# A change to a kernel

A Trainium2 kernel in raw Bass. Each change is traced through the code before it is run; then its result is given, and at the end why.

## The inputs

From the reference program:

~~~python
D_MODEL = 1024
BATCH = 1
SEQ = 1024
DEPTH = 1
DEC_BATCH = 8
DEC_SEQ = 1
PAST_LEN = 4096
PAGE_SIZE = 128
R_HEADS = 8
R_HEAD = 64
D_R = R_HEADS * R_HEAD
W_LORA = 64
A_LORA = 64
D_SHIFT = 3 * D_R + W_LORA + A_LORA
RWKV_SPLITS = (D_R, 2 * D_R, 3 * D_R, 3 * D_R + W_LORA)
RWKV_GN_EPS = 64e-5
N_HEADS = 8
N_KV = 2
HEAD_DIM = 64
D_N = N_HEADS * HEAD_DIM
D_KV = N_KV * HEAD_DIM
CMP_LEN = 32
CMP_STRIDE = 16
CMP_RATIO = CMP_LEN // CMP_STRIDE
SEL_BLOCK = 64
SEL_RATIO = SEL_BLOCK // CMP_STRIDE
N_SELECT = 16
WINDOW = 512
Q_BLOCK = 128
N_BRANCH = 3
P_DIM = 256
NORM_EPS = 1e-6
IN_SIZES = (D_SHIFT, D_R, D_N, D_KV, D_KV, D_KV, D_KV, D_KV, D_KV, N_BRANCH * N_HEADS, D_N, 2 * D_MODEL)
IN_SPLITS = tuple(int(c) for c in np.cumsum(IN_SIZES)[:-1])
D_IN = sum(IN_SIZES)
kernel_name = 'hybrid_rwkv7_nsa_decode_step'
~~~

The reference program's inputs, by name, type and shape:

~~~text
x_prompt: float32 [1, 1024, 1024]
x_sample: float32 [8, 1, 1024]
cache_k_cmp: float32 [1, 320, 128, 2, 64]
cache_v_cmp: float32 [1, 320, 128, 2, 64]
cache_k_sel: float32 [1, 320, 128, 2, 64]
cache_v_sel: float32 [1, 320, 128, 2, 64]
cache_k_win: float32 [1, 8, 512, 2, 64]
cache_v_win: float32 [1, 8, 512, 2, 64]
state_wkv: float32 [1, 8, 8, 64, 64]
state_shift: float32 [1, 8, 1664]
page_table: int32 [8, 32]
p_prompt: float32 [1, 1, 1024, 256]
p_sample: float32 [1, 8, 1, 256]
norm_g: float32 [1, 1024]
w_in: float32 [1, 1024, 6040]
rwkv_mu: float32 [1, 1664]
rwkv_w0: float32 [1, 512]
rwkv_wB: float32 [1, 64, 512]
rwkv_a0: float32 [1, 512]
rwkv_aB: float32 [1, 64, 512]
rwkv_k_k: float32 [1, 512]
rwkv_k_a: float32 [1, 512]
rwkv_r_k: float32 [1, 8, 64]
rwkv_ln_w: float32 [1, 512]
rwkv_ln_b: float32 [1, 512]
cmp_w1: float32 [1, 2, 2, 16, 64, 64]
cmp_b1: float32 [1, 2, 64]
cmp_w2: float32 [1, 2, 64, 64]
proj_r: float32 [1, 512, 1024]
proj_n: float32 [1, 512, 1024]
w_out: float32 [1, 1024, 1024]
w_pe: float32 [1, 256, 1024]
pe_norm_g: float32 [1, 1024]
w_pg: float32 [1, 1024, 1024]
final_norm_g: float32 [1024]
~~~

## The kernel

This version passes the check below. Parts that the changes do not touch are left out, as marked.

~~~python
import itertools
from contextlib import ExitStack
import concourse.bass as bass
from concourse import mybir
F32 = mybir.dt.float32
I32 = mybir.dt.int32
ALU = mybir.AluOpType
ACT = mybir.ActivationFunctionType
AX = mybir.AxisListType
P = 128
D = 1024
KC = D // P
NP = 1024
NB = 8
NT = NP // P
TT = NP + NB
CG = TT // 3
HD = 64
# ... lines 19 to 24 left out
KVW = 6 * 128 + 24
# ... lines 26 to 74 left out
def sample_step(nc, k, x, o, ctx):
# ... lines 76 to 85 left out
    in_s, vt_ps, vt_o, v_out, v_in, od, oj, sqd, root, dps, dupd, dvd = (ctx.sem(n) for n in (
# ... lines 87 to 90 left out
    one = Named()
# ... lines 92 to 118 left out
        order.eng = dve
        dve.wait_ge(v_in, 16)
        dve.wait_ge(in_s, 17 * 16)
        order(nc.vector.tensor_tensor(T, S, over_v(KK), ALU.mult))
        order(nc.vector.tensor_reduce(sa[:], T, AX.X, ALU.add))
        order(nc.vector.tensor_tensor(S, S, over_v(W), ALU.mult))
    def replaced(dve):
        order(nc.vector.tensor_tensor(T, over_k(sa[:]), over_v(BA), ALU.mult))
        order(nc.vector.tensor_tensor(S, S, T, ALU.subtract))
    def written(dve):
        order(nc.vector.tensor_tensor(T, over_k(v[:, V, :]), over_v(K), ALU.mult))
        nc.vector.tensor_tensor(S, S, T, ALU.add).then_inc(dvd, 1)
        dve.wait_ge(dvd, 1)
        order(nc.vector.tensor_tensor(T, S, over_v(R), ALU.mult))
    def read(dve):
        order(nc.vector.tensor_reduce(out[:], T, AX.X, ALU.add))
        order(nc.vector.tensor_reduce(mean[:], out[:], AX.X, ALU.add))
        order(nc.vector.tensor_scalar(mean[:], mean[:], 1.0 / HD, None, ALU.mult))
        order(nc.vector.tensor_scalar(out[:], out[:], mean[:, 0:1], None, ALU.subtract))
        order(nc.vector.tensor_tensor(sq[:], out[:], out[:], ALU.mult))
        order(nc.vector.tensor_reduce(var[:], sq[:], AX.X, ALU.add))
        nc.vector.tensor_scalar(var[:], var[:], 1.0 / HD, GN_EPS, ALU.mult, ALU.add).then_inc(sqd, 1)
    def scaled(dve):
        dve.wait_ge(root, 1)
        order(nc.vector.reciprocal(var[:], var[:]))
        order(nc.vector.scalar_tensor_tensor(out=out[:], in0=out[:], scalar=var[:, 0:1], in1=lw[:], op0=ALU.mult,
                                             op1=ALU.mult))
        for n in range(2):
            nc.vector.tensor_tensor(dup[:, n, :], out[:], lb[:], ALU.add).then_inc(dupd, 1)
    def join(dve):
        order = Order(dve, oj)
        dve.wait_ge(dps, 1)
        for q in range(2):
            h = slice(q * HD, (q + 1) * HD)
            src = k.ps[h, 6, 0:NR].rearrange("p (b t q) -> p q t b", b=NB, q=2)
            order(nc.vector.tensor_tensor(k.bon_s[h], src[:, q], k.bon_s[h], ALU.add))
        order(nc.vector.tensor_tensor(k.zgr[:, :, NP:TT], k.bon_s[:], k.zgr[:, :, NP:TT], ALU.mult))
    def root_(act):
        act.wait_ge(sqd, 1)
        nc.scalar.activation(var[:], var[:], ACT.Sqrt).then_inc(root, 1)
    def turn_back(pe):
        pe.wait_ge(dupd, 2)
        nc.tensor.transpose(k.ps[:, 6, 0:NR], dup[:].rearrange("p a n -> p (a n)"), k.ident[0:NR, 0:NR]).then_inc(dps, 1)
    def store(sp):
        sp.wait_ge(dvd, 1)
        k.stores(sp.dma_start(o.s_wkv[0].rearrange("b h i j -> (b h) i j"), S))
    one.load, one.turn, one.copy, one.spread, one.join = load, turn, copy, spread, join
    one.removed, one.replaced, one.written, one.read, one.scaled = removed, replaced, written, read, scaled
    one.copied, one.stored = vt_o, v_out
    one.root, one.turn_back, one.store = root_, turn_back, store
    return one
KV_HALF, KV_PAIRS = KVW // 2, NT // 2
# ... lines 171 to 179 stand in the diff
    sp.dma_start(k.cw1[0][:, 0:4 * KV_HALF].rearrange("p (c n) -> p c n", c=4), rows).then_inc(k.in_kv_first, 16)
def project_tokens(nc, k, x, o):
    half, quarter, nch = KV_HALF, KVW // 4, NP // 16
    slots = (0, 1, 2, 4)
    B, C, SAMPLE = 6, 7, 5
    with Stage(nc) as ctx:
        def sb(name, shape):
            return ctx.enter_context(nc.sbuf_tensor(name, shape, F32))
        w21, w12, w22 = sb("w_kv21", [P, 4, half]), sb("w_kv12", [P, 4, half]), sb("w_kv22", [P, 4, half])
        w11 = k.cw1[0][:, 0:4 * half].rearrange("p (c n) -> p c n", c=4)
        t0 = sb("w_kv_t0", [P, 4, half])
        t1 = k.cw1[1][:, 0:4 * half].rearrange("p (c n) -> p c n", c=4)
        small = sb("p_small", [P, 512])
        t2 = [k.zT[:, 12, 0:half], k.zT[:, 12, half:2 * half], k.dist_near[:, 0:half], small[:, 0:half]]
        sums = [k.cw1[1][:, 4 * half:4 * half + 512].rearrange("p (c n) -> p c n", c=4)] + [
            k.kT[:, :, i * P:(i + 1) * P] for i in (6, 7, 5)]
        pages_t = sb("pages_t", [NPAGE, NB])
        first, hid = (small[0:HD, n * 4 * NCMP:(n + 1) * 4 * NCMP].rearrange("p (a g c) -> p a g c", a=2, g=2) for n in range(2))
        in_w21, in_w12, in_w22 = ctx.sem("in_w_kv21"), ctx.sem("in_w_kv12"), ctx.sem("in_w_kv22")
        summed, copied, added, w_made, s_made = (ctx.sem(n) for n in (
            "kv_summed", "kv_copied", "kv_added", "kv_weight_sums", "kv_token_sums"))
        s_ps, s_out = ctx.sem("kv_sample_ps"), ctx.sem("kv_sample_out")
        turned, rows_a = ctx.sem("rows_turned"), ctx.sem("rows_by_act")
        in_cwa, in_cwb, in_dist, in_page = ctx.sem("in_cmp_wa"), ctx.sem("in_cmp_wb"), ctx.sem("in_dist"), ctx.sem("in_page_tabs")
        paged, pt_ps, ix_ps, rt_ps, gated, rest = (ctx.sem(n) for n in (
            "pages_float", "pages_turned", "pages_spread", "row_s_turned", "gates", "small_rows"))
        conv, fd, hd_, sd, outp, od = (ctx.sem(n) for n in (
            "cmp_conv", "cmp_first", "cmp_hidden", "cmp_silu", "cmp_out_ps", "cmp_out"))
        w1, w2 = cmp_w1_views(k, "p (a j u e) -> p a j u e", a=2), k.cw2
        one = sample_step(nc, k, x, o, ctx)
        block = ctx.enter_context(nc.Block())
        def after(name, p):
            return KV_ORDER.index((name, p)) + 1
        def copy_no(name, p):
            return KV_COPIED.index((name, p)) + 1
        def add_no(name, p):
            return KV_ADDED.index((name, p)) + 1
        def tokens(j, kh, p):
            i = 2 * p + j
            return k.xnT[:, 4 * kh:4 * kh + 4, i * P:(i + 1) * P]
        def block_out(j, h, p):
            return k.kvtok[:, 2 * p + j, h * half:(h + 1) * half]
        @block.sync
        def _(sp):
            def weights(dst, kh, h, sem):
                for c in range(0, 4, 2):
                    r = (4 * kh + c) * P
                    lo = OFF_KV + h * half
                    sp.dma_start(dst[:, c:c + 2, :], x.w_in[0, r:r + 2 * P, lo:lo + half].rearrange("(c p) n -> p c n", p=P)
                                 ).then_inc(sem, 16)
            weights(w21, 1, 0, in_w21)
            weights(w12, 0, 1, in_w12)
            weights(w22, 1, 1, in_w22)
            one.spread(sp, 0)
            one.load(sp)
# ... lines 235 to 237 left out
            one.spread(sp, 1)
# ... lines 239 to 243 left out
            one.store(sp)
            sp.wait_ge(summed, after("P6", 3))
# ... lines 246 to 248 left out
            sp.wait_ge(summed, after("P4", 3))
# ... lines 250 to 254 left out
        def _(pool):
            for p in range(KV_PAIRS):
                if p:
                    pool.wait_ge(summed, after("P5", p - 1))
                nc.gpsimd.tensor_tensor(sums[0], tokens(1, 0, p), tokens(1, 1, p), ALU.add).then_inc(s_made, 1)
                pool.wait_ge(s_made, 4 * p + 1)
                if p:
                    pool.wait_ge(summed, after("P6", p - 1))
                nc.gpsimd.tensor_tensor(sums[1], sums[0], tokens(0, 0, p), ALU.subtract).then_inc(s_made, 1)
                pool.wait_ge(s_made, 4 * p + 2)
                if p:
                    pool.wait_ge(summed, after("P3", p - 1))
                nc.gpsimd.tensor_tensor(sums[3], tokens(0, 1, p), sums[1], ALU.subtract).then_inc(s_made, 1)
                if p:
                    pool.wait_ge(summed, after("P7", p - 1))
                nc.gpsimd.tensor_tensor(sums[2], tokens(0, 0, p), tokens(1, 0, p), ALU.subtract).then_inc(s_made, 1)
        @block.tensor
        def _(pe):
            def turn_rows(i):
                j, p = i % 2, i // 2
                pe.wait_ge(added, max(add_no("P7", p), add_no("P2", p)) if j else max(add_no("P2", p), add_no("P3", p)))
                if j:
                    pe.wait_ge(copied, copy_no("P4", p))
                if i >= 2:
                    pe.wait_ge(rows_a, i - 1)
                elif i:
                    pe.wait_ge(s_out, 4)
                else:
                    pe.wait_ge(one.copied, 2)
                for n in range(4):
                    last = nc.tensor.transpose(k.ps[:, 4 + i % 2, n * P:(n + 1) * P],
                                               k.kvtok[:, i, slots[n] * P:(slots[n] + 1) * P], k.ident[:])
                last.then_inc(turned, 1)
            def product(name, p):
                left, right, bank = {"P1": (tokens(0, 0, p), w11, p), "P2": (tokens(0, 1, p), w21, C), "P5": (sums[0], t0, B),
                                     "P6": (sums[1], t1, p), "P3": (sums[3], w22, B), "P7": (sums[2], w12, p),
                                     "P4": (tokens(1, 1, p), t2, p)}[name]
                if name == "P1":
                    pe.wait_ge(k.in_kv_first, 16)
                elif name == "P2":
                    pe.wait_ge(in_w21, 32)
                    if p:
                        pe.wait_ge(added, add_no("P2", p - 1))
                elif name == "P5":
                    pe.wait_ge(w_made, 1)
                    pe.wait_ge(s_made, 4 * p + 1)
                    if p:
                        pe.wait_ge(added, add_no("P3", p - 1))
                elif name == "P6":
                    pe.wait_ge(w_made, 2)
                    pe.wait_ge(s_made, 4 * p + 2)
                    pe.wait_ge(copied, copy_no("P1", p))
                elif name == "P3":
                    pe.wait_ge(in_w22, 32)
                    pe.wait_ge(s_made, 4 * p + 3)
                    pe.wait_ge(copied, copy_no("P5", p))
                elif name == "P7":
                    pe.wait_ge(w_made, 3)
                    pe.wait_ge(s_made, 4 * p + 4)
                    pe.wait_ge(copied, copy_no("P6", p))
                else:
                    pe.wait_ge(w_made, 7)
                    pe.wait_ge(added, add_no("P7", p))
                for c in range(4):
                    last = nc.tensor.matmul(k.ps[:, bank, 0:half], left[:, c, :], right[c] if name == "P4" else right[:, c, :],
                                            start=(c == 0 and name in ("P1", "P5", "P2")), stop=(c == 3), skip_group_check=True)
                last.then_inc(summed, 1)
            def sample_rows():
                pe.wait_ge(one.copied, 2)
                pe.wait_ge(in_w12, 32)
                pe.wait_ge(in_w22, 32)
                for c in range(KC):
                    for t in range(4):
                        src = ((w11, w12), (w21, w22))[c // 4][t // 2]
                        last = nc.tensor.matmul(k.ps[32 * t:32 * t + NB, SAMPLE, 0:quarter], k.xnT[:, c, NP:TT],
                                                src[:, c % 4, t % 2 * quarter:(t % 2 + 1) * quarter], start=(c == 0),
                                                stop=(c == KC - 1))
                last.then_inc(s_ps, 1)
            for name, p in KV_ORDER:
                product(name, p)
                if (name, p) == ("P1", 0):
# ... lines 336 to 345 stand in the diff
                    nc.tensor.transpose(k.ps[0:NPAGE, 0, 0:NB], k.pages[:], k.ident[0:NB, 0:NB]).then_inc(pt_ps, 1)
                elif (name, p) == ("P4", 2):
                    pe.wait_ge(paged, 2)
                    pe.wait_ge(in_page, 16 * (1 + len(PAGE_TABLES)))
                    for hf in range(2):
# ... lines 351 to 357 stand in the diff
            pe.wait_ge(in_cwa, 16 * 9)
            pe.wait_ge(rows_a, NT)
            for j in range(16):
                if j == CW1_SPLIT:
                    pe.wait_ge(in_cwb, 16 * 8)
                for kv in range(2):
# ... lines 364 to 372 stand in the diff
                                           k.kvtok[0:NB, NT, slots[n] * P:(slots[n] + 1) * P], k.ident[0:NB, 0:NB])
            last.then_inc(rt_ps, 1)
            one.turn_back(pe)
            pe.wait_ge(sd, 1)
            for g in range(2):
                h = slice(g * HD, (g + 1) * HD)
                nc.tensor.matmul(k.ps[h, 2, 0:NCMP], w2[:, 0, :], hid[:, 0, g, :], start=True, stop=True)
                last = nc.tensor.matmul(k.ps[0:NCMP, 3, g * HD:(g + 1) * HD], hid[:, 1, g, :], w2[:, 1, :],
                                        start=True, stop=True)
            last.then_inc(outp, 1)
        @block.scalar
        def _(act):
            def copy_out(name, p):
                j, h, bank = {"P1": (0, 0, p), "P5": (1, 1, B), "P6": (0, 1, p), "P4": (1, 0, p)}[name]
                act.wait_ge(summed, after(name, p))
                nc.scalar.activation(block_out(j, h, p), k.ps[:, bank, 0:half], ACT.Copy).then_inc(copied, 1)
            def rows_out(i):
                act.wait_ge(turned, i + 1)
                nc.scalar.activation(k.kT[:, :, i * P:(i + 1) * P], k.ps[:, 4 + i % 2, :].rearrange("p (a n) -> p a n", n=P),
                                     ACT.Copy).then_inc(rows_a, 1)
            for name, p in KV_COPIED:
                copy_out(name, p)
                if (name, p) == ("P1", 0):
                    one.copy(act)
                elif (name, p) == ("P5", 1):
                    act.wait_ge(s_ps, 1)
                    act.wait_ge(one.stored, 16)
                    for t in range(4):
                        nc.scalar.activation(k.kvtok[0:NB, NT, t * quarter:(t + 1) * quarter],
# ... lines 402 to 422 stand in the diff
            nc.scalar.activation(k.kcT[:], k.ps[:, 2, 0:NCMP], ACT.Copy).then_inc(od, 1)
            nc.scalar.activation(k.vc[:], k.ps[0:NCMP, 3, 0:P], ACT.Copy).then_inc(od, 1)
        @block.vector
        def _(dve):
            def add_out(name, p):
                j, h, bank, held = {"P2": (0, 0, C, "P1"), "P3": (0, 1, B, "P6"), "P7": (1, 1, p, "P5")}[name]
                to = block_out(j, h, p)
                dve.wait_ge(summed, after(name, p))
                dve.wait_ge(copied, copy_no(held, p))
                nc.vector.tensor_tensor(to, k.ps[:, bank, 0:half], to, ALU.add).then_inc(added, 1)
            nc.vector.tensor_tensor(k.q_s[:], k.qT[:, :, NP:TT], bc(k.tab["q_unscale"][:], 2, NB), ALU.mult).then_inc(rest, 1)
            dve.wait_ge(k.in_kv_first, 16)
            dve.wait_ge(in_w12, 32)
            nc.vector.tensor_tensor(t0[:], w12[:], w11, ALU.subtract).then_inc(w_made, 1)
            dve.wait_ge(in_w22, 32)
            dve.wait_ge(w_made, 1)
            nc.vector.tensor_tensor(t1, w22[:], t0[:], ALU.subtract).then_inc(w_made, 1)
            dve.wait_ge(s_ps, 1)
            nc.vector.tensor_tensor(w12[:], w22[:], w12[:], ALU.subtract).then_inc(w_made, 1)
            dve.wait_ge(in_w21, 32)
            dve.wait_ge(w_made, 3)
            for c in range(4):
                nc.vector.tensor_tensor(t2[c], w21[:, c, :], t1[:, c, :], ALU.subtract).then_inc(w_made, 1)
            add_out("P2", 0)
            dve.wait_ge(in_page, 16 * (1 + len(PAGE_TABLES)))
            nc.vector.tensor_copy(k.pages[:], k.pages_i[:]).then_inc(paged, 1)
            add_out("P3", 0)
            add_out("P7", 0)
            add_out("P2", 1)
            one.removed(dve)
            add_out("P3", 1)
            add_out("P7", 1)
            add_out("P2", 2)
            one.replaced(dve)
# ... lines 457 to 464 stand in the diff
                                               k.tab["mod8"][:, 0:1], ALU.mult, ALU.add)
            last.then_inc(rest, 1)
            add_out("P3", 3)
            add_out("P7", 3)
            add_out("P2", 3)
            one.read(dve)
            one.scaled(dve)
            dve.wait_ge(fd, 2)
            for kv in range(2):
                nc.vector.tensor_tensor(hid[:, kv, :, :], k.ps[HD:P, 0:2, kv * nch + 1:(kv + 1) * nch],
                                        first[:, kv, :, :], ALU.add).then_inc(hd_, 1)
            dve.wait_ge(rt_ps, 1)
            nc.vector.tensor_copy(k.rowT_s[:], k.ps[:, 4, 0:4 * NB].rearrange("p (a b) -> p a b", b=NB)).then_inc(rest, 1)
            one.join(dve)
            dve.wait_ge(gated, 2)
            nc.vector.tensor_scalar(k.gates[:, 0, 0:8], k.gates[:, 0, 0:8], k.tab["seen"][:, 0:1], None, ALU.mult).then_inc(rest, 1)
def shape_tables():
    import numpy as np
    p = np.arange(P)
    r, c = p[:, None] % HD, np.arange(HD)[None, :]
    t = {"ident": np.eye(P), "ident2": (r == c), "upper1": (r < c) & (r // 2 == c // 2), "lower": c < r}
    t["level_mask"] = np.stack([(r // (2 * b) == c // (2 * b)) & (r // b % 2 == 1) & (c // b % 2 == 0)
                                for b in (1,) + LEVELS], 1)
    t["gmask"] = np.concatenate([r <= c, r < c], 1)
    t["chunk_mask"] = np.broadcast_to(np.arange(HT) % HD != 0, (P, HT))
    slopes = 2.0 ** (-np.arange(1, 9.0))
    dist = p[:, None] - (np.arange(W_SEL)[None] - (NP - P))
    sel = np.where(dist >= 0, dist, BIG)
    dist = p[:, None] - (np.arange(W_WIN)[None] - 512)
    win = np.where((dist >= 0) & (dist <= 512), dist, BIG)
    dist = p[:, None] - 16 * (np.arange(W_CMP)[None] - 8 * (NT - 1)) - 15.5
    cmp = np.where(dist >= 15.5, dist, BIG)
    t["dist"] = np.concatenate([sel, win, cmp], 1)
    head_slope = slopes[np.arange(NPAIR)[None] + 4 * (p[:, None] // HD)]
    t["q_scale"] = -HD ** -0.5 / head_slope
    t["q_unscale"] = head_slope
    t["seen"] = (p >= 31)[:, None]
    q, r = np.arange(NROW), np.arange(8.0)
    pages = np.arange(NPAGE)[:, None, None]
    t["page_of"] = pages == (np.arange(2)[None, :, None] * 16 + p[None, None, :] // 8)
    t["mod8"] = np.stack([p % 8, p % 8 * 8], 1)
    start = 16 * (np.arange(2)[None, :] * P + p[:, None])
    t["cmp_bias"] = np.where(start[:, :, None] + 31 <= PAST, slopes * (PAST - start[:, :, None] - 15.5), BIG)
    t["dup8"] = np.arange(NB)[:, None] == np.arange(2 * NB)[None, :] // 2
    t["tie_mask"] = np.broadcast_to(np.arange(64)[None, :] < np.arange(64)[:, None], (2 * NB, 64, 64))
    t["slot_no"] = np.broadcast_to(np.arange(NSLOT), (2 * NB, NSLOT))
    t["block_pos"] = np.broadcast_to(64 * np.arange(64), (2 * NB, 64))
    t["slot_of"] = np.arange(NSLOT)[:, None] == q[None, :] // 8
    t["unit_of"] = p[:, None] % 32 // 4 == 2 * np.arange(4)[None] + p[:, None] // 32 % 2
    t["own_row"] = np.where(np.arange(NB)[:, None] == np.arange(NQ)[None, :] // 8, 0.0, BIG)
    t["win_bias"] = slopes * (512 - 4 * p[:, None, None] - np.arange(4)[None, :, None])
# ... lines 516 to 525 left out
Z_PRODUCTS = ("P1", "P5", "P6", "P3", "P2", "P7", "P4")
Z_TILES = (12, 4, 0, 8, 1, 5, 9, 2, 6, 10, 3, 7, 11)
def project_input(nc, k, x, o):
# ... lines 529 to 531 left out
    done_at = [1 + order.index((n, 2)) for n in range(Z_FIRST)]
    with Stage(nc) as ctx:
# ... lines 534 to 622 left out
        def _(pool):
# ... lines 624 to 632 left out
            for n, t in enumerate(Z_TILES[:-1]):
# ... lines 634 to 645 left out
                nc.gpsimd.tensor_tensor(s[:, 1:NP], k.zT[:, t, 0:NP - 1], k.zT[:, t, 1:NP], ALU.subtract).then_inc(diffed, 1)
                nc.gpsimd.tensor_tensor(s[:, NP:TT], st[:, t, :], k.zT[:, t, NP:TT], ALU.subtract).then_inc(diffed, 1)
        @block.tensor
        def _(pe):
# ... lines 650 to 677 left out
            def pair_product(name, p, i):
                left = {"P1": pair_w(p, 0, 0), "P5": sums[:, 0], "P6": sums[:, 1], "P3": sums[:, 3],
                        "P2": pair_w(p, 0, 1), "P7": sums[:, 2], "P4": pair_w(p, 1, 1)}[name]
                right = {"P1": xv[:, 0:4, i, 0, :], "P5": tx[:, 0, :, i, :], "P6": tx[:, 1, :, i, :], "P3": xv[:, 4:8, i, 1, :],
                         "P2": xv[:, 4:8, i, 0, :], "P7": tx[:, 2, :, i, :], "P4": tx[:, 3, :, i, :]}[name]
                bank = {"P5": 4 + i, "P3": 4 + i, "P2": 6 + i}.get(name, bank_a(p, i))
# ... lines 684 to 691 left out
                elif name == "P5":
# ... lines 693 to 696 left out
                elif name == "P6":
# ... lines 698 to 700 left out
                elif name == "P3":
                    pe.wait_ge(s_made, 4 * p + 3)
                    pe.wait_ge(q_copy, 8 * p + 3 + i)
                elif name == "P2":
# ... lines 705 to 709 left out
                elif name == "P7":
# ... lines 711 to 716 left out
                for c in range(4):
                    last = nc.tensor.matmul(k.ps[:, bank, 0:cq], left[:, c, :], right[:, c, :],
                                            start=(c == 0 and name in ("P1", "P5", "P2")), stop=(c == 3), skip_group_check=True)
# ... lines 720 to 740 left out
            for p in range(Z_PAIRS):
                for name in Z_PRODUCTS:
                    for i in range(2):
                        pair_product(name, p, i)
                        if p == Z_PAIRS - 1 and name == "P4" and i == 0:
# ... lines 746 to 748 left out
        def _(act):
# ... lines 750 to 778 left out
            for u, (n, g) in enumerate(order):
                act.wait_ge(summed, u + 1)
                nc.scalar.activation(k.zT[:, Z_TILES[n], g * CG:(g + 1) * CG], k.ps[:, u % 6, 0:CG], ACT.Copy).then_inc(copied, 1)
                if g == 2:
                    act.wait_ge(copied, u + 1)
                    nc.scalar.activation(zlast[:, Z_TILES[n], :], k.zT[:, Z_TILES[n], NP - 1:TT], ACT.Copy).then_inc(saved, 1)
            for p in range(Z_PAIRS):
# ... lines 786 to 793 left out
                for j, t in enumerate((a, b)):
                    act.wait_ge(q_add, 6 * p + (2, 6)[j])
                    nc.scalar.activation(zlast[:, t, :], k.zT[:, t, NP - 1:TT], ACT.Copy).then_inc(saved, 1)
# ... lines 797 to 806 left out
        def _(dve):
# ... lines 808 to 847 left out
            def mix_last():
# ... lines 849 to 856 left out
                nc.vector.tensor_tensor(s[:, NP:TT], st[:, t, :], z[:, NP:TT], ALU.subtract).then_inc(last_d, 1)
# ... lines 858 to 862 left out
                nc.vector.tensor_tensor(s[:, mid:NP], z[:, mid - 1:NP - 1], z[:, mid:NP], ALU.subtract).then_inc(last_d, 1)
# ... lines 864 to 881 left out
            for n in range(4):
                dve.wait_ge(t_made if n else out_v, n if n else NT + 1)
                to, one, other = ((tx[:, 0], xv[:, 0:4, :, 1, :], xv[:, 0:4, :, 0, :]), (tx[:, 1], xv[:, 4:8, :, 1, :], tx[:, 0]),
                                  (tx[:, 2], xv[:, 4:8, :, 1, :], xv[:, 0:4, :, 1, :]),
                                  (tx[:, 3], xv[:, 4:8, :, 0, :], tx[:, 1]))[n]
                nc.vector.tensor_tensor(to, one, other, ALU.subtract).then_inc(t_made, 1)
# ... lines 888 to 915 left out
HT = NP // 2
# ... lines 917 to 930 left out
    at = 0
# ... lines 932 to 942 left out
    before = early + sum(SIDE_FIRST) + (m - 1) * sum(SIDE_SLOTS)
    n = before + sum((SIDE_LAST if m == NU else SIDE_SLOTS)[:slot])
    return SIDE_TOTAL if m == NU and slot == len(SIDE_LAST) else n
def rwkv_prompt(nc, k, x, o):
    with Stage(nc) as ctx:
# ... lines 948 to 984 left out
        s.s_lora, s.s_ssq, s.s_bon, s.s_sig, s.s_root, s.s_act, s.s_dve = (ctx.sem(f"rw_s_{n}") for n in (
            "lora_ps", "sumsq_ps", "bonus_ps", "sigmoid", "root", "kept", "order"))
# ... lines 987 to 1019 left out
        z_s = k.zT[:, :, NP:TT]
# ... lines 1021 to 1031 left out
        def _(pe):
            def side(m, slot):
                for i in range(side_at(m, slot), side_at(m, slot + 1)):
                    n, phase, c = i // SIDE_STEPS, i % SIDE_STEPS // KC, i % KC
                    if phase == 0 and c == 0:
# ... lines 1037 to 1039 left out
                        if n - 1 in SIDE_KEPT:
                            pe.wait_ge(s.side_kept, SIDE_KEPT.index(n - 1) + 1)
# ... lines 1042 to 1047 left out
                    for f in range(2):
                        for e, bank, g in ((phase, SIDE_A, 2 * n), (1 - phase, SIDE_B, 2 * n + 1)):
                            last = nc.tensor.matmul(k.ps[half(f), bank, 0:CG], w.side[half(e), g // 3 % 2, c, half(f)],
                                                    k.xnT[half(e), c, third(g)], start=(phase == 0 and c == 0),
                                                    stop=(phase == 1 and c == KC - 1), skip_group_check=True)
# ... lines 1053 to 1155 left out
            for m in range(NU):
# ... lines 1157 to 1298 left out
                for cp in range(4):
                    for n, (lhs, rhs) in enumerate(((w.WQ[:, :, :, 1, :], w.Gbr[:]), (w.V[:], w.Gkr[:]))):
                        for q in range(2):
                            for e in range(2):
                                last = nc.tensor.matmul(k.ps[half(q), 2 + e, cp * HD:(cp + 1) * HD],
                                                        lhs[half(e), q, cp, :], rhs[half(e), q, cp, :],
                                                        start=(n == 0 and cp == 0), stop=False, skip_group_check=True)
# ... lines 1306 to 1318 left out
                for c in range(8):
                    for q in range(2):
                        last = nc.tensor.matmul(k.ps[half(q), 2 + c % 2, c // 2 * HD:(c // 2 + 1) * HD],
                                                w.SC[half(q), first + c, :], w.Rs[half(q), c % 2, c // 2, :],
                                                start=False, stop=(c >= 6), skip_group_check=True)
# ... lines 1324 to 1335 left out
        def _(act):
# ... lines 1337 to 1350 left out
            def side_keep(n):
                act.wait_ge(s.side, n + 1)
                if n:
                    act.wait_ge(s.side_out, 2 * SIDE_KEPT[SIDE_KEPT.index(n) - 1] + 1)
# ... lines 1355 to 1357 left out
            def side_first(n):
                act.wait_ge(s.side_kept, SIDE_KEPT.index(n) + 1)
# ... lines 1360 to 1786 left out
def cmp_w1_views(k, pattern, **sizes):
    return [part[:].rearrange(pattern, j=n, u=2, e=HD, **sizes) for part, n in zip(k.cw1, (CW1_SPLIT, 16 - CW1_SPLIT))]
def load_cmp_weights(sp, x, w1, lo, hi, sem):
    n = 0
    for half in range(2):
        for kv in range(2):
            for u in range(2):
                sp.dma_start(w1[half * HD:(half + 1) * HD, kv, :, u, :],
                             x.cmp_w1[0, kv, u, lo:hi].rearrange("j d e -> d j e")).then_inc(sem, 16)
                n += 1
    return n
NCMP = NP // 16 - 1
W_SEL, W_WIN, W_CMP = NP, 640, 120
# ... lines 1800 to 1802 left out
class PromptPlan:
    def __init__(self):
        self.N = 4 * NT
        self.steps, self.last_step = [], []
        for n in range(self.N):
# ... lines 1808 to 1817 left out
            for part in rest:
                for s in packed:
                    if sum(q[3] for q in s) + part[3] <= 512:
                        s.append(part)
                        break
                else:
                    packed.append([part])
            self.steps += packed + [[part] for part in full] if i in AT_SHORT_FIRST else [[part] for part in full] + packed
# ... lines 1826 to 1842 left out
        self.place, self.freed, live, at = {}, {}, [], 0
        size = AT_RING + 2 * NP
# ... lines 1845 to 1858 left out
        for (n, br, g), m in self.freed.items():
            first = min(s for s, parts in enumerate(self.steps) for part in parts if part[0] == n and part[1] == br)
# ... lines 1861 to 1902 left out
def attend_prompt(nc, k, x, o):
    plan = PromptPlan()
    NPT = AT_SLOTS
    with Stage(nc) as ctx:
# ... lines 1907 to 1909 left out
        spare = k.kT[:, 0:2, :].rearrange("p a n -> p (a n)")
# ... lines 1911 to 1943 left out
        def _(pe):
            def score(s):
# ... lines 1946 to 1948 left out
                for n, br, lo, w, first, final in plan.steps[s]:
                    j, i = n // NT, AT_ORDER[n % NT]
                    keys = k.kcT if br == 0 else k.kT[:, 1 + br, :]
# ... lines 1952 to 2098 left out
def load_block_weights(sp, x, w1, kv, lo, hi, sem):
    n = 0
    for i in range(4):
        for dh in range(2):
            for u in range(2):
                sp.dma_start(w1[32 * i:32 * i + 32, :, dh, u, :],
                             x.cmp_w1[0, kv, u, lo:hi, 32 * dh:32 * dh + 32, :].rearrange("j d e -> d j e")).then_inc(sem, 16)
# ... lines 2106 to 2108 left out
def compress_sample(nc, k, x):
    ring, units = 4, [(kv, q) for kv in range(2) for q in range(NB // 2)]
    with Stage(nc) as ctx:
# ... lines 2112 to 2136 left out
        def _(sp):
# ... lines 2138 to 2148 left out
            for part in range(4):
                sp.wait_ge(parted, part + 1)
                at = slice(2 * part * D, 2 * (part + 1) * D if part < 3 else KC * TT)
# ... lines 2152 to 2164 left out
        def _(pe):
            def convolve(v, part):
                kv, s, dh = units[v][0], v % 2, part // 2
                for j in range(8 * (part % 2), 8 * (part % 2) + 8):
                    for i in range(4):
                        h = slice(32 * i, 32 * i + 32)
                        part, at = (w1v, j) if kv else (w1k[0], j) if j < CW1_SPLIT else (w1k[1], j - CW1_SPLIT)
                        last = nc.tensor.matmul(k.ps[:, 4 * s + i, 0:256], part[h, at, dh, :, :].rearrange("p u e -> p (u e)"),
# ... lines 2173 to 2177 left out
            def project(v):
                kv, s = units[v][0], v % 2
                pe.wait_ge(sd, v + 1)
                for bb in range(2):
                    for g in range(2):
                        at = 1 + (2 * g + bb) * 256
                        if kv == 0:
# ... lines 2185 to 2224 left out
        def _(act):
            def second_out(v):
                kv, q = units[v]
                act.wait_ge(w2p, v + 1)
                src = k.ps[:, 4 * (v % 2):4 * (v % 2) + 2, 256:512]
                if kv == 0:
# ... lines 2231 to 2236 left out
            for v in range(NU):
                kv = units[v][0]
# ... lines 2239 to 2246 left out
                nc.scalar.activation(by_block(first[:, 1:1025]), conv_out(slice(0, HD), v % 2), ACT.Identity,
                                     bias=k.vec[0:HD, V_B1 + kv:V_B1 + kv + 1]).then_inc(fd, 1)
# ... lines 2249 to 2306 left out
        self.at, self.out = 0, 0
# ... lines 2308 to 2335 left out
CQ = TT // 4
PRODUCTS = ("P1", "P5", "P6", "P2", "P7", "P3", "P4")
GATE_PRODUCTS = ("P1", "P5", "P6", "P3", "P7", "P2", "P4")
# ... lines 2339 to 2355 left out
def attend_sample(nc, k, x):
    NBG, NBLK, HB = 2 * NB, 64, 32
    with Stage(nc) as ctx:
# ... lines 2359 to 2366 left out
        kT = [kT01[:, 0], kT01[:, 1], kT23[:, 0], kT23[:, 1]]
# ... lines 2368 to 2452 left out
        def _(pe):
# ... lines 2454 to 2491 left out
            for q in range(4):
                for hf in range(2):
                    for t in range(4):
                        b, d, h, cols = unit(q, t)
                        last = nc.tensor.matmul(k.ps[h, 5, (4 + q) * HD:(5 + q) * HD], k.s_cmp[:, hf, cols], k.vcs[:, b, hf, d],
                                                start=(hf == 0), stop=(hf == 1), skip_group_check=True)
# ... lines 2498 to 2515 left out
            def window_values():
                pe.wait_ge(w_done, 1)
                pe.wait_ge(in_vw, 16)
                for q in range(4):
                    for r in range(5):
                        for t in range(4):
                            b, d, h, cols = unit(q, t)
                            if r < 4:
                                last = nc.tensor.matmul(k.ps[h, 4, (4 + q) * HD:(5 + q) * HD], k.s_win[:, r, cols],
                                                        vw[:, b, r * P + d.start:r * P + d.stop], start=(r == 0), stop=False,
                                                        skip_group_check=True)
                            else:
                                last = nc.tensor.matmul(k.ps[h, 4, (4 + q) * HD:(5 + q) * HD], k.n_win[:, cols],
                                                        k.row_s[:, 5 * P + d.start:5 * P + d.stop], start=False, stop=True,
                                                        skip_group_check=True)
                last.then_inc(wpv, 1)
            for q in range(4):
# ... lines 2533 to 2552 left out
                for a in range(2):
                    for t in range(4):
                        b, d, h, cols = unit(q, t)
                        nc.tensor.matmul(k.ps[h, 2 + a, :], k.qbd[d, 4 * (b // 4):4 * (b // 4) + 4, :].rearrange("p b h -> p (b h)"),
                                         kT[t][d, 4 * a:4 * a + 4, :].rearrange("p r n -> p (r n)"), start=True, stop=False)
# ... lines 2558 to 2578 left out
                for r in range(8):
                    for t in range(4):
                        b, d, h, cols = unit(q, t)
                        last = nc.tensor.matmul(k.ps[h, 5, q * HD:(q + 1) * HD], probT[:, r, h],
                                                ring_v[q % 2][:, t, r * P + d.start:r * P + d.stop], start=(r == 0), stop=(r == 7),
                                                skip_group_check=True)
# ... lines 2585 to 2590 left out
        def _(act):
# ... lines 2592 to 2602 left out
            for q in range(4):
                for t in range(4):
# ... lines 2605 to 2607 left out
                    nc.scalar.activation(kT[t][:, 0:4, :], k.ps[:, 0, :].rearrange("p (r n) -> p r n", n=P), ACT.Copy).then_inc(kta, 1)
# ... lines 2609 to 2622 left out
        def _(dve):
# ... lines 2624 to 2653 left out
            for a in range(2):
                part = slice(32 * a, 32 * a + 32)
                one, other = bc(imp[:, part], 2, NBLK), bc(imp[:], 1, 32)
                order(nc.vector.tensor_tensor(gt, other, one, ALU.is_gt))
                order(nc.vector.tensor_tensor(eq, other, one, ALU.is_equal))
                order(nc.vector.tensor_tensor(eq, eq, tie[:, part, :], ALU.mult))
                order(nc.vector.tensor_tensor(gt, gt, eq, ALU.add))
                order(nc.vector.tensor_reduce(rank[:, part], gt, AX.X, ALU.add))
# ... lines 2662 to 2700 left out
            for q in range(4):
                for t in range(4):
# ... lines 2703 to 2705 left out
                    nc.vector.tensor_copy(kT[t][:, 4:8, :], k.ps[:, 1, :].rearrange("p (r n) -> p r n", n=P)).then_inc(ktv, 1)
# ... lines 2707 to 2724 left out
            for B in range(2):
                for g in range(2):
                    d, at = slice(g * HD, (g + 1) * HD), HB * (2 * B + g)
                    z = k.zgn[d, :, NP + 4 * B:NP + 4 * B + 4]
                    src = k.ps[d, 3, at:at + HB].rearrange("p (b h) -> p h b", h=8)[:, 4 * g:4 * g + 4, :]
                    order(nc.vector.tensor_tensor(z, z, src, ALU.mult))
def merge_branches(nc, k, x):
    with Stage(nc) as ctx:
# ... lines 2733 to 2769 left out
        def stationary(u, n, name, c):
            j, half = {"P1": (0, 0), "P2": (0, 1), "P4": (1, 1)}.get(name, (None, None))
            if j is None:
                q = {"P5": 0, "P6": 1, "P7": 2, "P3": 3}[name]
# ... lines 2774 to 2776 left out
        def moving(u, n, name, c, i):
            if u < GATE_UNITS:
                return {"P1": xv[:, c, i, 0, :], "P5": tx[:, 0, c, i, :], "P6": tx[:, 1, c, i, :], "P2": xv[:, 4 + c, i, 0, :],
                        "P7": xv[:, c, i, 1, :], "P3": xv[:, 4 + c, i, 1, :], "P4": tx[:, 2, c, i, :]}[name]
            of = {"P1": branch(n, 0, 0), "P5": branch_sum(0, n), "P6": branch_sum(1, n), "P2": branch(n, 1, 0),
                  "P7": branch_sum(2, n), "P3": branch(n, 1, 1), "P4": branch_sum(3, n)}[name]
# ... lines 2783 to 2793 left out
        def _(pe):
            for r in range(MERGE_ROUNDS):
# ... lines 2796 to 2798 left out
                for name in PRODUCTS:
                    for i in range(2):
                        bank = {"P2": 4 + i, "P5": 6 + i, "P3": 6 + i}.get(name, bank_a(r, i))
# ... lines 2802 to 2806 left out
                        elif name == "P5":
# ... lines 2808 to 2811 left out
                        elif name == "P6":
# ... lines 2813 to 2815 left out
                        elif name == "P2":
                            if r:
                                pe.wait_ge(added, 6 * (r - 1) + 1 + i)
                        elif name == "P7":
# ... lines 2820 to 2822 left out
                        elif name == "P3":
# ... lines 2824 to 2828 left out
                        for c in range(tiles):
                            last = nc.tensor.matmul(k.ps[:, bank, 0:CQ], stationary(u, n, name, c), moving(u, n, name, c, i),
                                                    start=(c == 0 and name in ("P1", "P5", "P2")), stop=(c == tiles - 1),
                                                    skip_group_check=True)
# ... lines 2833 to 2858 left out
        def _(dve):
            def operand_sum(u, q):
# ... lines 2861 to 2866 left out
                one, other, op = ((weights(u, 1, 0), weights(u, 1, 1), ALU.add), (sums_of(u, 0), weights(u, 0, 0), ALU.subtract),
                                  (weights(u, 0, 0), weights(u, 1, 0), ALU.subtract),
                                  (weights(u, 0, 1), sums_of(u, 1), ALU.subtract))[q]
                nc.vector.tensor_tensor(sums_of(u, q), one, other, op).then_inc(s_made, 1)
            def input_sum(q):
                if q:
                    dve.wait_ge(tx_made, q)
                to, one, other = ((tx[:, 0], xv[:, 0:4, :, 1, :], xv[:, 0:4, :, 0, :]), (tx[:, 1], xv[:, 4:8, :, 1, :], tx[:, 0]),
                                  (xv[:, 0:4, :, 1, :], xv[:, 4:8, :, 1, :], xv[:, 0:4, :, 1, :]),
                                  (tx[:, 2], xv[:, 4:8, :, 0, :], tx[:, 1]))[q]
                nc.vector.tensor_tensor(to, one, other, ALU.subtract).then_inc(tx_made, 1)
            def branch_sums(q, group, before):
# ... lines 2879 to 2881 left out
                for n in range(2):
                    one, other = ((branch(n, 0, 1), branch(n, 0, 0)), (branch(n, 1, 1), branch_sum(0, n)),
                                  (branch(n, 1, 1), branch(n, 0, 1)), (branch(n, 1, 0), branch_sum(1, n)))[q]
                    nc.vector.tensor_tensor(branch_sum(q, n), one, other, ALU.subtract).then_inc(tz_made, 1)
            def finished(r, b):
                u, n = unit_of(r)
                j, h = ((0, 0), (1, 1), (0, 1), (1, 0))[b]
                for i in range(2):
                    dve.wait_ge(summed, 14 * r + (7, 9, 11, 13)[b] + i)
                    f, q = u % 4 + 4 * j, held[:, min(b, 2), i, :]
                    part = k.ps[:, (4 + i, bank_a(r, i), 6 + i, bank_a(r, i))[b], 0:CQ]
                    gate = k.mT[:, f, columns(i, h)] if n == 0 else gate_block(f, i, h)
                    if b < 3:
                        dve.wait_ge(copied, 6 * r + (1, 3, 5)[b] + i)
                        to = q if r >= GATE_UNITS else gate_block(f, i, h)
                        nc.vector.tensor_tensor(to, part, q, ALU.add).then_inc(added, 1)
                        part = q
                        if r >= GATE_UNITS:
                            dve.wait_ge(added, 6 * r + 2 * b + i + 1)
                    if r >= GATE_UNITS:
                        if n == 1 and u == GATE_UNITS and b == 0 and i == 0:
                            dve.wait_ge(sigd, 8 * GATE_UNITS)
                        nc.vector.tensor_tensor(gate, part, gate, ALU.mult).then_inc(gated, 1)
# ... lines 2905 to 2939 left out
def finish_tokens(nc, k, x, o):
    Q, LO, NPR = D // 4, NP - 24, NT // 2
    BA, BB, BCC = (0, 1), 2, 3
    with Stage(nc) as ctx:
# ... lines 2944 to 2978 left out
        def part(j, half, p):
# ... lines 2980 to 2983 left out
        def factors(name, u):
# ... lines 2985 to 2987 left out
            return {"P1": (part(0, 0, p), w[:, 0:4, cols(0)], a, True),
                    "P5": (sums[:, s, 0], wot[:, 0], BCC, True),
                    "P6": (sums[:, s, 1], wot[:, 1], a, False),
                    "P2": (part(0, 1, p), w[:, 4:8, cols(0)], BB, True),
                    "P7": (sums[:, s, 2], w[:, 0:4, cols(1)], a, False),
                    "P3": (sums[:, s, 3], w[:, 4:8, cols(1)], BCC, False),
                    "P4": (part(1, 1, p), wot[:, 2], a, False)}[name]
# ... lines 2995 to 3028 left out
        def _(pe):
            def product(name, u):
                left, right, bank, first = factors(name, u)
                for c in range(4):
                    last = nc.tensor.matmul(k.ps[:, bank, :], left[:, c, :], right[:, c, :], start=(first and c == 0),
                                            stop=(c == 3), skip_group_check=True)
                return last
            def out_product(name, p):
                if name == "P1" and p >= 2:
                    pe.wait_ge(h_out, 7 * (p - 1))
                elif name == "P5":
# ... lines 3040 to 3043 left out
                elif name == "P6":
# ... lines 3045 to 3047 left out
                elif name == "P7":
# ... lines 3049 to 3051 left out
                elif name == "P3":
                    pe.wait_ge(s_made, 4 * p + 4)
                elif name == "P4":
# ... lines 3055 to 3057 left out
            def gate_product(name, p):
# ... lines 3059 to 3067 left out
                elif name == "P5":
# ... lines 3069 to 3074 left out
                elif name == "P6":
# ... lines 3076 to 3078 left out
                elif name == "P3":
                    pe.wait_ge(s_made, 4 * u + 4)
                    pe.wait_ge(g_copy, 3 * p + 2)
                elif name == "P7":
                    pe.wait_ge(tg_made, 3)
                    pe.wait_ge(g_copy, 3 * p + 3)
                elif name == "P2":
                    if p:
                        pe.wait_ge(g_add, 3 * p)
                elif name == "P4":
# ... lines 3089 to 3162 left out
            for name in PRODUCTS:
                out_product(name, 0)
                if name == "P2":
# ... lines 3166 to 3173 left out
            for name in PRODUCTS:
                out_product(name, 2)
                if name == "P6":
                    y_total()
                elif name == "P3":
                    turn(0)
            for name in PRODUCTS:
# ... lines 3181 to 3183 left out
                elif name == "P2":
                    turn(2)
            for p in range(NPR):
                for name in GATE_PRODUCTS:
# ... lines 3188 to 3190 left out
                    elif name == "P5":
# ... lines 3192 to 3300 left out
        def _(dve):
            def operand_sums(u):
# ... lines 3303 to 3309 left out
                nc.vector.tensor_tensor(to[0], part(1, 0, p), part(1, 1, p), ALU.add).then_inc(s_made, 1)
                nc.vector.tensor_tensor(to[2], part(0, 0, p), part(1, 0, p), ALU.subtract)
                dve.wait_ge(s_made, 4 * u + 1)
                nc.vector.tensor_tensor(to[1], to[0], part(0, 0, p), ALU.subtract).then_inc(s_made, 2)
                dve.wait_ge(s_made, 4 * u + 3)
                nc.vector.tensor_tensor(to[3], part(0, 1, p), to[1], ALU.subtract).then_inc(s_made, 1)
# ... lines 3316 to 3359 left out
            def weight_sums(w, n, done):
                if n:
                    dve.wait_ge(done, n)
                to, one, other = ((wot[:, 0], w[:, 0:4, cols(1)], w[:, 0:4, cols(0)]), (wot[:, 1], w[:, 4:8, cols(1)], wot[:, 0]),
                                  (w[:, 0:4, cols(1)], w[:, 4:8, cols(1)], w[:, 0:4, cols(1)]),
                                  (wot[:, 2], w[:, 4:8, cols(0)], wot[:, 1]))[n]
                nc.vector.tensor_tensor(to, one, other, ALU.subtract).then_inc(done, 1)
# ... lines 3367 to 3377 left out
            for p in range(NPR):
# ... lines 3379 to 3392 left out
                if p == 0:
# ... lines 3394 to 3398 left out
                    nc.vector.tensor_copy(pT[:, :, NP:TT], k.ps[:, 1, 256:256 + 2 * NB].rearrange("p (a b) -> p a b", b=NB)).then_inc(p_o, 1)
# ... lines 3400 to 3439 left out
def hybrid_trunk(nc, tables, ins, outs):
# ... lines 3441 to 3449 left out
    with ExitStack() as ctx:
# ... lines 3451 to 3462 left out
        k.ps = ctx.enter_context(nc.psum_tensor("ps", [P, 8, 512], F32))
# ... lines 3464 to 3501 left out
        with ExitStack() as pr:
# ... lines 3503 to 3507 left out
            k.kT = psb("kT", [P, 4, NP])
# ... lines 3509 to 3567 left out
~~~

## The check

Each version is built for the chip and then run in the instruction-level simulator with its race detector on. The run must end, and the outputs must be finite and agree with the reference within bounds. A version can fail by a data race, a semaphore race, a deadlock, NaN or inf, wrong values, a read of memory that it has not written, or a refusal by the build. The simulator fills memory that was never written with NaN and refuses most reads of bytes that still belong to an earlier tile.

## Change 1, to the kernel above

~~~diff
--- before.py
+++ after.py
@@ -171,9 +171,11 @@
 KV_ORDER = (("P1", 0), ("P1", 1), ("P1", 2), ("P1", 3), ("P2", 0),
             ("P5", 0), ("P6", 0), ("P3", 0), ("P7", 0), ("P2", 1),
             ("P5", 1), ("P4", 0), ("P6", 1), ("P3", 1), ("P7", 1), ("P2", 2),
-            ("P5", 2), ("P4", 1), ("P6", 2), ("P3", 2), ("P7", 2),
-            ("P5", 3), ("P4", 2), ("P6", 3), ("P3", 3), ("P7", 3), ("P2", 3), ("P4", 3))
+            ("P5", 2), ("P6", 2), ("P3", 2), ("P4", 1), ("P5", 3), ("P6", 3),
+            ("P7", 2), ("P3", 3), ("P7", 3), ("P4", 2), ("P2", 3), ("P4", 3))
+KV_TURNS = (("P6", 1), ("P3", 1), ("P6", 2), ("P5", 3), ("P4", 2), ("P2", 3))
 KV_COPIED = [u for u in KV_ORDER if u[0] in ("P1", "P5", "P6", "P4")]
+KV_ROWS_AFTER = {("P6", 1): (0, 1), ("P6", 2): (2,), ("P6", 3): (3,), ("P4", 2): (4,), ("P4", 3): (5,)}
 KV_ADDED = [u for u in KV_ORDER if u[0] in ("P2", "P3", "P7")]
 def load_first_kv(sp, k, x):
     rows = x.w_in[0, 0:4 * P, OFF_KV:OFF_KV + KV_HALF].rearrange("(c p) n -> p c n", p=P)
@@ -336,10 +338,8 @@
                     one.turn(pe)
                 elif (name, p) == ("P2", 0):
                     sample_rows()
-                elif name == "P6" and p:
-                    turn_rows(2 * p - 2)
-                elif name == "P3" and 0 < p < 3:
-                    turn_rows(2 * p - 1)
+                elif (name, p) in KV_TURNS:
+                    turn_rows(KV_TURNS.index((name, p)))
                 elif (name, p) == ("P5", 2):
                     pe.wait_ge(paged, 1)
                     pe.wait_ge(copied, copy_no("P4", 0))
@@ -351,7 +351,7 @@
                         last = nc.tensor.matmul(k.ps[:, 0, 16 + hf * NB:16 + (hf + 1) * NB], k.tab["page_of"][:, hf, :], pages_t[:],
                                                 start=True, stop=True)
                     last.then_inc(ix_ps, 1)
-            for i in range(5, NT):
+            for i in range(len(KV_TURNS), NT):
                 turn_rows(i)
             pe.wait_ge(rest, 2)
             pe.wait_ge(copied, copy_no("P4", 1))
@@ -364,9 +364,9 @@
                     for g in range(2):
                         h = slice(g * HD, (g + 1) * HD)
                         part, at = (w1[0], j) if j < CW1_SPLIT else (w1[1], j - CW1_SPLIT)
-                        last = nc.tensor.matmul(k.ps[:, g, kv * nch:(kv + 1) * nch], part[h, kv, at, :, :].rearrange("p u e -> p (u e)"),
-                                                k.kT[h, kv, j:NP:16], start=(j == 0 and kv == 0), stop=(j == 15),
-                                                skip_group_check=True)
+                        for u in range(2):
+                            last = nc.tensor.matmul(k.ps[u * HD:(u + 1) * HD, g, kv * nch:(kv + 1) * nch], part[h, kv, at, u, :],
+                                                    k.kT[h, kv, j:NP:16], start=(j == 0), stop=(j == 15), skip_group_check=True)
             last.then_inc(conv, 1)
             for n in range(4):
                 last = nc.tensor.transpose(k.ps[:, 4, n * NB:(n + 1) * NB],
@@ -402,21 +402,19 @@
                                              k.ps[32 * t:32 * t + NB, SAMPLE, 0:quarter], ACT.Copy).then_inc(s_out, 1)
                     act.wait_ge(s_out, 4)
                     nc.scalar.activation(k.row_s[:], k.kvtok[0:NB, NT, 0:6 * P], ACT.Copy).then_inc(gated, 1)
-                elif name == "P6" and p:
-                    rows_out(2 * p - 2)
-                    if p < 3:
-                        rows_out(2 * p - 1)
-            for i in range(5, NT):
+                for i in KV_ROWS_AFTER.get((name, p), ()):
+                    rows_out(i)
+            for i in range(len(KV_TURNS), NT):
                 rows_out(i)
             act.wait_ge(added, len(KV_ADDED))
             act.wait_ge(copied, len(KV_COPIED))
             nc.scalar.activation(k.gates[:], k.kvtok[:, 0:NT, 6 * P:KVW], ACT.Sigmoid).then_inc(gated, 1)
             nc.scalar.activation(k.gate_s[:], k.kvtok[0:NB, NT, 6 * P:KVW], ACT.Sigmoid).then_inc(gated, 1)
+            one.root(act)
             act.wait_ge(conv, 1)
             for kv in range(2):
                 nc.scalar.activation(first[:, kv, :, :], k.ps[0:HD, 0:2, kv * nch:kv * nch + NCMP], ACT.Identity,
                                      bias=k.vec[0:HD, V_B1 + kv:V_B1 + kv + 1]).then_inc(fd, 1)
-            one.root(act)
             act.wait_ge(hd_, 2)
             nc.scalar.activation(hid, hid, ACT.Silu).then_inc(sd, 1)
             act.wait_ge(outp, 1)
@@ -457,8 +455,8 @@
             dve.wait_ge(pt_ps, 1)
             nc.vector.tensor_copy(pages_t[:], k.ps[0:NPAGE, 0, 0:NB]).then_inc(paged, 1)
             add_out("P3", 2)
+            one.written(dve)
             add_out("P7", 2)
-            one.written(dve)
             dve.wait_ge(ix_ps, 1)
             for hf in range(2):
                 last = nc.vector.tensor_scalar(k.chunk_idx[:, hf, :], k.ps[:, 0, 16 + hf * NB:16 + (hf + 1) * NB], 8.0,
~~~

### Trace

1. Hunks in order.
 - KV_ORDER moves P4(1), P7(2), P4(2), P3(3), P2(3) and others. KV_TURNS and KV_ROWS_AFTER are new names. This renumbers `summed`, `copied`, `added`.
 - PE: turns are keyed by `(name, p) in KV_TURNS`, inside the if/elif chain (banks 4, 5; `turned`, `rows_a`).
 - PE: the tail loop starts at `len(KV_TURNS)` = 6.
 - PE convolution: each matmul is split by u into 64-partition halves of banks 0 and 1, with `start=(j == 0)` in place of `start=(j == 0 and kv == 0)`.
 - ACT: `rows_out` follows KV_ROWS_AFTER; tail from 6; `one.root` moves before the `conv` wait.
 - DVE: `one.written` moves before `add_out("P7", 2)`.

2. New numbering.
 `summed`: P1(0..3) 1-4, P2(0) 5, P5(0) 6, P6(0) 7, P3(0) 8, P7(0) 9, P2(1) 10, P5(1) 11, P4(0) 12, P6(1) 13, P3(1) 14, P7(1) 15, P2(2) 16, P5(2) 17, P6(2) 18, P3(2) 19, P4(1) 20, P5(3) 21, P6(3) 22, P7(2) 23, P3(3) 24, P7(3) 25, P4(2) 26, P2(3) 27, P4(3) 28.
 `copied`: P1 1-4, P5(0) 5, P6(0) 6, P5(1) 7, P4(0) 8, P6(1) 9, P5(2) 10, P6(2) 11, P4(1) 12, P5(3) 13, P6(3) 14, P4(2) 15, P4(3) 16.
 `added`: P2(0) 1, P3(0) 2, P7(0) 3, P2(1) 4, P3(1) 5, P7(1) 6, P2(2) 7, P3(2) 8, P7(2) 9, P3(3) 10, P7(3) 11, P2(3) 12.
 Does DVE issue its adds in that order? Its printed calls run P2(0), P3(0), P7(0), P2(1), P3(1), P7(1), P2(2), P3(2), P7(2), P3(3), P7(3), P2(3): the same list.

3. Are PSUM banks 6 and 7 safe under the new order? P5(3) in bank 6 waits `add_no("P3", 2)` = 8, which reads bank 6 last. P3(3) waits `copied` 13. P2(3) in bank 7 waits `added` 7. For banks p, P7(2) waits `copied` 11, P4(1) waits `added` 6, P4(2) waits `added` 9. Each reuse has its wait.

4. Pool sums. For p=3, sums[0] waits P5(2) = 17, sums[1] waits P6(2) = 18, sums[3] waits P3(2) = 19, sums[2] waits P7(2) = 23. PE needs `s_made` 13 at P5(3), 14 at P6(3), 15 at P3(3), 16 at P7(3). P7(2) comes before P7(3) and needs only 12, so Pool does not stall PE. sums[3] sits in kT columns of tile 5; `rows_out(5)` needs `turned` 6, from a transpose issued after P3(3) on PE, and the Trainium skill's tensor engine page says matmuls complete in program order. That overlap is ordered.

5. Row turns 0 to 3. Turn 0, after P6(1): `added` 2 and `one.copied`. Turn 1, after P3(1): `added` 3, `copied` 8, `s_out` 4 for bank 5. Turn 2, after P6(2): `added` 5, `rows_a` 1. Turn 3, after P5(3): `added` 6, `copied` 12, `rows_a` 2. ACT does rows 0, 1 after copying P6(1), row 2 after P6(2), then P4(1), P5(3), P6(3), row 3. Every value arrives without waiting on a later instruction.

6. Turn 4 is listed as ("P4", 2). Does the chain already use that key? The new branch is `elif (name, p) in KV_TURNS:`, followed by `elif (name, p) == ("P5", 2):` and, further down, the unchanged `elif (name, p) == ("P4", 2):`. The last of these holds `pe.wait_ge(paged, 2)`, the two page_of matmuls into bank 0, and `last.then_inc(ix_ps, 1)`. ("P4", 2) is the fifth member of KV_TURNS, so Python takes the turn branch and never tests the later one. Neither the page_of matmuls nor the increment of `ix_ps` is emitted. The keys ("P5", 2), ("P1", 0) and ("P2", 0) are not in KV_TURNS, so those branches survive.

7. Who waits on `ix_ps`? DVE: after `add_out("P7", 2)` comes `dve.wait_ge(ix_ps, 1)`. The only printed increment is the one in the dead branch, and the semaphore is created in this stage by `ctx.sem(n)` under "pages_spread". DVE stops with `added` at 9.
 Forward from there: P4(2) needs `added` 9 and runs. Turn 4 needs `added` 8 and `rows_a` 3 and runs. P2(3) needs `added` 7 and runs. Turn 5 needs `added` 9, `copied` 15 and `rows_a` 4; ACT copies P4(2), then row 4, so it runs. P4(3) waits `add_no("P7", 3)` = 11, but `add_out("P3", 3)` stands behind the blocked DVE wait. PE stops there, and ACT stops at `summed` 28 for P4(3). SP's wait on `after("P4", 3)` cannot be met either.

8. Is the move of `one.written` earlier harmful? It follows `replaced` on the same engine, every step inside passes through `order` or `dvd`, and it needs nothing from P7(2). `store` waits `dvd` 1. It closes on `dve.wait_ge(dvd, 1)` and the store's own wait.

9. `one.root` before `conv`: it waits `sqd`, incremented at the end of `one.read`, which precedes DVE's wait on `fd`. By itself this order does not block: `read` depends on adds and `dvd`, not on the convolution.

10. Convolution flags. For j=0, the kv=0 matmuls into banks 0 and 1 (both halves u) carry `start=True`; then kv=1 matmuls, in the same banks and same quadrants but other columns, carry `start=True` again. The Trainium skill's PSUM page says such a first matmul clears the written bits of the whole 2 KiB bank over the quadrants it writes, and that a second open group's start makes the first group's next matmul overwrite. So at j=1, the kv=0 matmul with `start=False` finds its bits clear and overwrites: the j=0 term of the kv=0 (key) columns is lost. That would give finite wrong values in the compressed keys, but PE reaches it only after P4(3), which never issues.

11. Weighing. Two faults stand. The shadowed ("P4", 2) branch leaves `ix_ps` at 0 on every schedule, and DVE, PE and ACT all halt before the convolution, so the lost j=0 term is never met. No race was found on the way to the stop. The forecast is a hang, met at `dve.wait_ge(ix_ps, 1)`.

Verdict before the run: it deadlocks (chance of passing: 2 in 100).

### Result

The version deadlocked.

~~~text
DeadlockException: Deadlock detected!
simulate(): machine quiescent with 27 timeline(s) still parked — deadlock:
  Core 0: DVE is stuck at I-9898 (TensorScalarPtr, kernel.py:462): pages_spread (Sem133) is 0 an
~~~

## Trying a fix

Steps 6 and 7 found it: the message, cut after "an", shows DVE parked on `pages_spread`, still 0, that is `ix_ps`. After P4(2) both the turn and the page matmuls must be emitted. The overwritten j=0 term of step 10 needs mending too: kv=0 alone may start.

~~~diff
--- before.py
+++ after.py
@@ -341,5 +341,5 @@
                 elif (name, p) in KV_TURNS:
                     turn_rows(KV_TURNS.index((name, p)))
-                elif (name, p) == ("P5", 2):
+                if (name, p) == ("P5", 2):
                     pe.wait_ge(paged, 1)
                     pe.wait_ge(copied, copy_no("P4", 0))
@@ -367,5 +367,5 @@
                         for u in range(2):
                             last = nc.tensor.matmul(k.ps[u * HD:(u + 1) * HD, g, kv * nch:(kv + 1) * nch], part[h, kv, at, u, :],
-                                                    k.kT[h, kv, j:NP:16], start=(j == 0), stop=(j == 15), skip_group_check=True)
+                                                    k.kT[h, kv, j:NP:16], start=(j == 0 and kv == 0), stop=(j == 15), skip_group_check=True)
             last.then_inc(conv, 1)
             for n in range(4):
~~~

A separate chain emits turn 4 and then the page matmuls, so `ix_ps` reaches 1. Turn 4 needs only `added` 8 and `rows_a` 3, both reached before the DVE wait. In the convolution kv=0 clears each half of both banks, and kv=1 overwrites its clear columns and then accumulates. The remaining risk is in left-out SP loads: P4(2) now follows P6(3), so a load released by P6(3) could touch its operands. That seems unlikely. Chance of passing: 83 in 100.

The patched version passed the check.

The run confirms that the two hunks together end the deadlock with outputs within bounds; the patched version was not run on a chip. The patch cures the fault and adds no wait beyond those of the page branch that it restores. Of the change it takes back only `start=(j == 0)`; the split of the convolution by `u` stays. The convolution hunk was not tested alone, so its need rests on the code. The forecast guessed at left-out SP loads; the race detector reported none. A separate `if` for `("P4", 2)` would also do.

## Why change 1 failed

Membership in one `if`/`elif` chain decides the case, and the rule comes from the code: Python takes the first true branch only. Before the change the turn branches tested only P6 and P3 names, and the other earlier branches tested `("P1", 0)`, `("P2", 0)` and `("P5", 2)`, so the page branch was reached. A chip would hang too: the program holds a wait with no increment.

The trace in hindsight. The trace's forecast was right. Step 1 has two slips: P2(3) is 27th in `KV_ORDER` before and after the change, and the order of the P2, P3 and P7 products among themselves is the same, so `summed` and `copied` are renumbered but `added` is not. Step 2 lists the right numbers, so nothing later depends on the slips. Step 6 decided it by finding the shadowed branch, and step 7 followed it to the DVE wait with the right counts.

Step 10's second fault, the repeated `start=True` in the convolution, agrees with the written-bits rule of the skill's PSUM page. The failing run stopped before it, and the patched version does not have it, so no run showed it. The patched version keeps the new product order, the row turns and the moved `one.written` and `one.root`, so its run bears out steps 3, 4, 5, 8 and 9 in the simulator. Steps 5 and 8 rest in part on left-out lines: the increments of `one.copied` and the definition of `order` are not printed.

To carry over. When an edit adds a membership test to an `if`/`elif` chain that emits instructions, check each member against the later keys of the chain, and for each body that is now skipped look up who waits on its increments.
